# A change to a kernel

A Trainium2 kernel in Tile. Each change is traced through the code before it is run; then its result is given, and at the end why.

## The inputs

From the reference program:

~~~python
D_MODEL = 4096
BATCH = 1
SEQ = 256
DEPTH = 1
MIX_W = D_MODEL
HEAD_DIM = 128
ATTN_W = MIX_W // 2
CONV_W = MIX_W - ATTN_W
N_ATTN_HEADS = ATTN_W // HEAD_DIM
N_CONV_GROUPS = CONV_W // HEAD_DIM
BLOCK = 256
TOPK = 3
QCHUNK = 32
CONV_WIDTH = 3
NUM_BUCKETS = 32
MAX_DISTANCE = 128
EPS = 1e-6
PROJ_W = 4 * ATTN_W + 4 * CONV_W
kernel_name = "hymba_moba_shortconv_t5bias"
_drawn_inputs = setup_inputs
def setup_inputs(seed: int = 0) -> dict:
    key = jax.random.key(seed)
    ks = jax.random.split(key, 8)
    x = jax.random.normal(ks[0], (BATCH, SEQ, D_MODEL), jnp.float32)
    norm_gain = 1.0 + 0.02 * jax.random.normal(ks[1], (DEPTH, D_MODEL), jnp.float32)
    w_in = jax.random.normal(ks[2], (DEPTH, D_MODEL, PROJ_W), jnp.float32) * D_MODEL ** -0.5
    conv_w = jax.random.normal(ks[3], (DEPTH, CONV_WIDTH, CONV_W), jnp.float32) * CONV_WIDTH ** -0.5
    w_out = jax.random.normal(ks[4], (DEPTH, ATTN_W + CONV_W, D_MODEL), jnp.float32) * (ATTN_W + CONV_W) ** -0.5
    rel_bias = 0.5 * jax.random.normal(ks[5], (NUM_BUCKETS, N_ATTN_HEADS), jnp.float32)
    final_gain = 1.0 + 0.02 * jax.random.normal(ks[6], (D_MODEL,), jnp.float32)
    return {"x": x, "norm_gain": norm_gain, "w_in": w_in, "conv_w": conv_w,
            "w_out": w_out, "rel_bias": rel_bias, "final_gain": final_gain}
def setup_inputs(seed=0):
    import zlib
    import numpy as np
    out = dict(_drawn_inputs(seed))
    spreads = {}
    factors = {'norm_gain': 3.477, 'final_gain': 7.926, 'rel_bias': 5.913}
    for name, (base, spread) in spreads.items():
        noise = np.random.default_rng([zlib.crc32(name.encode()), seed]).standard_normal(out[name].shape)
        drawn = base * np.exp(spread * noise) if base else spread * noise
        out[name] = jnp.asarray(drawn.astype(out[name].dtype))
    for name, factor in factors.items():
        out[name] = (out[name] * factor).astype(out[name].dtype)
    return out
~~~

## The kernel

This version passes the check below.

~~~python
from contextlib import ExitStack
import numpy as np
import concourse.bass as bass
import concourse.tile as tile
from concourse import mybir
from concourse._compat import with_exitstack
from concourse.masks import make_identity
F32 = mybir.dt.float32
F32R = mybir.dt.float32r
BF16 = mybir.dt.bfloat16
AF = mybir.ActivationFunctionType
ALU = mybir.AluOpType
AX = mybir.AxisListType
P = 128
S = 256
D = 4096
KT = D // P
H = 16
G = 16
HG = 4
NDC = 8
EPS = 1e-6
SCALE = 128 ** -0.5
MASKED = -1e30
WTILE = 2048
HALF = WTILE // 2
WARM = 8
LEAD = 2
KEPT = 12
BUCKETS = 32
EDGES = [16, 19, 21, 24, 27, 31, 35, 40, 46, 52, 59, 67, 77, 87, 99, 113]
@with_exitstack
def hymba_layer(ctx: ExitStack, tc: tile.TileContext, xT, xres, gain, w, convw, wout,
                relb, onehot, fgain, out):
    nc = tc.nc
    PSUM = bass.MemoryType.PSUM
    psmm = ctx.enter_context(tc.tile_pool(name="psmm", bufs=4, space=PSUM))
    psat = ctx.enter_context(tc.tile_pool(name="psat", bufs=1, space=PSUM))
    dram = ctx.enter_context(tc.tile_pool(name="dram", bufs=1, space=bass.MemoryType.DRAM))
    const = ctx.enter_context(tc.tile_pool(name="const", bufs=1, side="left"))
    wp = ctx.enter_context(tc.tile_pool(name="wp", bufs=1, side="left"))
    m_a = const.tile([P, H, 2, S], F32R, name="m_a")
    g_sb = const.tile([P, KT], F32, name="g_sb")
    zero = const.tile([P, 512], BF16, name="zero")
    nc.vector.memset(zero, 0.0)
    warm = psat.tile([P, 512], F32, name="pO")
    for _ in range(WARM):
        nc.tensor.matmul(warm, zero[:, :P], zero, start=True, stop=True)
    spare = const.tile([P, 2], F32, name="spare")
    nc.scalar.copy(spare, zero[:, :2])
    ident = const.tile([P, P], F32, name="ident")
    make_identity(nc, ident)
    ones = const.tile([P, 2], F32, name="ones")
    nc.gpsimd.memset(ones, 1.0)
    rT = const.tile([P, 4], F32, name="rT")
    rQ = const.tile([P, 4], F32, name="rQ")
    cw = const.tile([P, G, 3], F32, name="cw")
    ss = const.tile([P, 2, NDC], F32, name="ss")
    bias_d = dram.tile([H, P, 384], F32, name="bias_d")
    stack = ExitStack()
    xp = stack.enter_context(tc.tile_pool(name="xp", bufs=1, side="left"))
    x_hl = xp.tile([P, KT, 2, S], F32R, name="x_hl")
    right = ExitStack()
    ap_ = right.enter_context(tc.tile_pool(name="attn", bufs=1, side="right"))
    raws, xrs = {}, {}
    acc = ap_.tile([P, 4 * S], F32, name="acc")
    def load(i):
        raw = raws[i] = wp.tile([P, WTILE], F32, name="raw", bufs=3)
        src = w[i] if i < w.shape[0] else wout[i - w.shape[0]]
        if i < KT // 4:
            xrs[i] = ap_.tile([P, 4, S], F32, name="xr", tag="qk"[i % 2])
        if i < LEAD:
            for j in range(4):
                nc.sync.dma_start(xrs[i][:, j], xT[i][:, j * S:(j + 1) * S])
                if i + j == 0:
                    nc.sync.dma_start(g_sb, gain)
                nc.sync.dma_start(raw[:, j * 512:(j + 1) * 512], src[:, j * 512:(j + 1) * 512])
            return
        if i < KT // 4:
            nc.sync.dma_start(xrs[i], xT[i].rearrange("p (k t) -> p k t", k=4))
        nc.sync.dma_start(raw, src)
    def split(i, h):
        raw = raws[i][:, h * HALF:(h + 1) * HALF]
        hi = wp.tile([P, HALF], F32R, name="hi", bufs=4)
        lo = wp.tile([P, HALF], F32R, name="lo", bufs=4)
        n = HALF // 2 if i < LEAD else HALF
        for j in range(2):
            if i < KT // 4:
                k = 4 * i + 2 * h + j
                xk, g = xrs[i][:, 2 * h + j], g_sb[:, k:k + 1]
                nc.scalar.activation(x_hl[:, k, 0], xk, AF.Copy, scale=g)
            if j * n < HALF:
                c = slice(j * n, (j + 1) * n)
                nc.scalar.copy(hi[:, c], raw[:, c])
                nc.vector.tensor_tensor(lo[:, c], raw[:, c], hi[:, c].bitcast(F32), ALU.subtract)
            if i < KT // 4:
                nc.vector.scalar_tensor_tensor(x_hl[:, k, 1], xk, g, x_hl[:, k, 0].bitcast(F32),
                                               op0=ALU.mult, op1=ALU.subtract)
        return hi, lo
    def squares(c):
        xf = xrs.pop(c).rearrange("p k t -> p (k t)")
        if c == 0:
            nc.scalar.activation(acc, xf, AF.Square)
        else:
            sq = ap_.tile([P, 4 * S], F32, name="sq", tag="z")
            nc.scalar.activation(sq, xf, AF.Square)
            nc.gpsimd.tensor_tensor(acc, acc, sq, ALU.add)
    def rsqrt(dst, ps, n):
        v = const.tile([P, n], F32, name="rs_v", tag=f"rs_v{n}")
        s = const.tile([P, n], F32, name="rs_s", tag=f"rs_s{n}")
        nc.vector.tensor_scalar(v, ps, 1.0 / D, EPS, op0=ALU.mult, op1=ALU.add)
        nc.scalar.activation(s, v, AF.Sqrt)
        nc.vector.reciprocal(dst, s)
        nc.vector.tensor_tensor(s, dst, dst, ALU.mult)
        nc.vector.tensor_tensor(s, s, v, ALU.mult)
        nc.vector.tensor_scalar(s, s, -0.5, 1.5, op0=ALU.mult, op1=ALU.add)
        nc.vector.tensor_tensor(dst, dst, s, ALU.mult)
    def token_scale():
        ps = psat.tile([P, 512], F32, name="pS")
        nc.vector.tensor_tensor(acc[:, :2 * S], acc[:, :2 * S], acc[:, 2 * S:], ALU.add)
        nc.vector.tensor_tensor(acc[:, :S], acc[:, :S], acc[:, S:2 * S], ALU.add)
        for t in range(2):
            nc.tensor.matmul(ps[:, 2 * t:2 * t + 2], acc[:, t * P:(t + 1) * P], ones,
                             start=True, stop=True)
        rsqrt(rT, ps[:, :4], 4)
        nc.vector.tensor_scalar(rQ, rT, SCALE, None, op0=ALU.mult)
    def bias_rows():
        tab = ap_.tile([BUCKETS + 1, H], F32, name="tab", tag="lg", bufs=2)
        nc.vector.memset(tab, MASKED)
        nc.sync.dma_start(tab[:BUCKETS], relb)
        oh = ap_.tile([BUCKETS + 1, 384], F32, name="oh", tag="bt", bufs=2)
        nc.sync.dma_start(oh, onehot)
        ps = psat.tile([P, 512], F32, name="pT")
        nc.tensor.matmul(ps[:H, :384], tab, oh, start=True, stop=True)
        row = ap_.tile([H, 384], F32, name="row", tag="pt", bufs=2)
        nc.vector.tensor_copy(row, ps[:H, :384])
        nc.sync.dma_start(bias_d, row[:, None, :].to_broadcast([H, P, 384]))
    later = {}
    tick = [0]
    def after(n, f, *a):
        later.setdefault(tick[0] + n, []).append((f, a))
    def parts_of(dst, src):
        nc.scalar.copy(dst[:, 0], src)
        nc.vector.tensor_tensor(dst[:, 1], src, dst[:, 0].bitcast(F32), ALU.subtract)
    def r_(t):
        return rT[:, 2 * t:2 * t + 1]
    V, Z, Q, K, QK, SM, PT, AM = {}, {}, {}, {}, {}, {}, {}, {}
    def v_done(g, ps):
        V[g] = ap_.tile([P, 2, 512], F32, name="v", tag="v")
        for t in range(2):
            nc.scalar.activation(V[g][:, t], ps[t], AF.Copy, scale=r_(t))
    def z_done(g, ps):
        Z[g] = ap_.tile([P, 2, 512], F32, name="z", tag="z")
        for t in range(2):
            nc.scalar.activation(Z[g][:, t], ps[t], AF.Silu, scale=r_(t))
    def q_done(g, ps):
        Q[g] = ap_.tile([P, 2, 512], F32, name="q", tag="q")
        for t in range(2):
            nc.scalar.activation(Q[g][:, t], ps[t], AF.Copy, scale=rQ[:, 2 * t:2 * t + 1])
    def k_done(g, ps):
        K[g] = ap_.tile([P, 2, 512], F32, name="k", tag="k")
        for t in range(2):
            nc.scalar.activation(K[g][:, t], ps[t], AF.Copy, scale=r_(t))
        for j in range(HG):
            after(1 + 2 * j, turn, g * HG + j)
    def turn(h):
        g, c = h // HG, (h % HG) * P
        ps = psat.tile([P, 512], F32, name="pT")
        for n, src in enumerate((Q, K)):
            for t in range(2):
                nc.tensor.transpose(ps[:, n * S + t * P:n * S + (t + 1) * P], src[g][:, t, c:c + P], ident)
        QK[h] = ap_.tile([P, 512], F32, name="qk", bufs=2)
        nc.vector.tensor_copy(QK[h], ps)
        bt = ap_.tile([P, 384], F32, name="bt", bufs=2)
        base = bias_d.offset + h * P * 384
        nc.sync.dma_start(bt[:, :S], bass.AP(tensor=bias_d.tensor, offset=base + 127,
                                             ap=[[383, P], [1, S]]))
        nc.sync.dma_start(bt[:, S:], bass.AP(tensor=bias_d.tensor, offset=base + 255,
                                             ap=[[383, P], [1, P]]))
        after(1, scores, h, bt)
    def scores(h, bt):
        qk = QK.pop(h)
        ps = psat.tile([P, 512], F32, name="pS")
        nc.tensor.matmul(ps[:, :S], qk[:, P:S], qk[:, S:], start=True, stop=True)
        nc.tensor.matmul(ps[:, S:384], qk[:, :P], qk[:, S:384], start=True, stop=True)
        lg = ap_.tile([P, 384], F32, name="lg", bufs=2)
        nc.vector.tensor_tensor(lg, ps[:, :384], bt, ALU.add)
        st = ap_.tile([P, 6], F32, name="st", bufs=3)
        for n, (a, b) in enumerate(((0, S), (S, 384))):
            nc.vector.tensor_reduce(st[:, n:n + 1], lg[:, a:b], axis=AX.X, op=ALU.max, negate=True)
            nc.scalar.activation(lg[:, a:b], lg[:, a:b], AF.Exp, bias=st[:, n:n + 1],
                                 accum_out=st[:, 2 + n:3 + n])
        nc.vector.reciprocal(st[:, 4:6], st[:, 2:4])
        SM[h] = lg, st
        after(2, probs, h)
    def probs(h):
        ps = psat.tile([P, 512], F32, name="pT")
        lg, st = SM[h]
        for j in range(3):
            nc.tensor.transpose(ps[:, j * P:(j + 1) * P], lg[:, j * P:(j + 1) * P], ident)
        PT[h] = ap_.tile([P, 384], F32, name="pt", bufs=2)
        nc.scalar.copy(PT[h], ps[:, :384])
        after(1, values, h)
    def values(h):
        g, c = h // HG, (h % HG) * P
        v, pt = V[g][:, :, c:c + P], PT.pop(h)
        st = SM.pop(h)[1]
        ps = psat.tile([P, 512], F32, name="pO")
        nc.tensor.matmul(ps[:, :P], pt[:, S:], v[:, 0], start=True, stop=True)
        nc.tensor.matmul(ps[:, P:S], pt[:, :P], v[:, 0], start=True, stop=False)
        nc.tensor.matmul(ps[:, P:S], pt[:, P:S], v[:, 1], start=False, stop=True)
        AM[h] = ap_.tile([P, 2, P], F32, name="am", bufs=2)
        for t in range(2):
            nc.vector.scalar_tensor_tensor(AM[h][:, t], ps[:, t * P:(t + 1) * P], st[:, 5 - t:6 - t],
                                           Z[g][:, t, c:c + P], op0=ALU.mult, op1=ALU.mult)
        after(1, mixed, h)
    def mixed(h):
        am = AM.pop(h)
        ps = psat.tile([P, 512], F32, name="pO")
        for t in range(2):
            nc.tensor.transpose(ps[:, t * P:(t + 1) * P], am[:, t], ident)
        parts_of(m_a[:, h], ps[:, :S])
    cv = {}
    def open_conv():
        right.close()
        cv["pool"] = ctx.enter_context(tc.tile_pool(name="conv", bufs=1, side="right"))
        cv["m"] = cv["pool"].tile([P, G, 2, S], F32R, name="m_c")
        nc.sync.dma_start(cw, convw)
    def h_done(g, ps):
        if g == 0:
            open_conv()
        cv["h"] = cv["pool"].tile([P, 2, 512], F32, name="ch", tag="hz")
        for t in range(2):
            nc.scalar.activation(cv["h"][:, t], ps[t], AF.Copy, scale=r_(t))
    def c_done(g, ps):
        cv["s"] = cv["pool"].tile([P, 2, 512], F32, name="s")
        for t in range(2):
            nc.vector.scalar_tensor_tensor(cv["s"][:, t], ps[t], r_(t), cv["h"][:, t],
                                           op0=ALU.mult, op1=ALU.mult)
    def zc_done(g, ps):
        cv["z"] = cv["pool"].tile([P, 2, 512], F32, name="cz", tag="hz")
        for t in range(2):
            nc.scalar.activation(cv["z"][:, t], ps[t], AF.Silu, scale=r_(t))
    def b_done(g, ps):
        b = cv["pool"].tile([P, 2, 512], F32, name="b")
        for t in range(2):
            nc.vector.scalar_tensor_tensor(b[:, t], ps[t], r_(t), cv["z"][:, t],
                                           op0=ALU.mult, op1=ALU.mult)
        for j in range(4):
            after(1 + j, conv, 4 * g + j, cv["s"][:, :, j * P:(j + 1) * P], b[:, :, j * P:(j + 1) * P])
    def conv(n, s, b):
        ps = psat.tile([P, 512], F32, name="pT" if n % 2 else "pS")
        for t in range(2):
            nc.tensor.transpose(ps[:, t * P:(t + 1) * P], s[:, t], ident)
        for t in range(2):
            nc.tensor.transpose(ps[:, S + t * P:S + (t + 1) * P], b[:, t], ident)
        y = cv["pool"].tile([P, S], F32, name="y", bufs=2)
        nc.scalar.activation(y, ps[:, :S], AF.Copy, scale=cw[:, n, 2:3])
        for j in (1, 2):
            nc.vector.scalar_tensor_tensor(y[:, j:], ps[:, :S - j], cw[:, n, 2 - j:3 - j], y[:, j:],
                                           op0=ALU.mult, op1=ALU.add)
        nc.vector.tensor_tensor(y, ps[:, S:], y, ALU.mult)
        parts_of(cv["m"][:, n], y)
    fin = {}
    def open_out():
        stack.close()
        fin["pool"] = ctx.enter_context(tc.tile_pool(name="fin", bufs=1, side="left"))
        fin["hg"] = fin["pool"].tile([P, 2, D], F32, name="hg")
    def out_load(c):
        xr = fin["pool"].tile([P, 2, 512], F32, name="xres", bufs=2)
        nc.sync.dma_start(xr, xres[c].rearrange("p (t f) -> p t f", t=2))
        gf = fin["pool"].tile([P, 512], F32, name="gf", bufs=2)
        nc.sync.dma_start(gf, bass.AP(tensor=fgain.tensor, offset=fgain.offset + c * 512,
                                      ap=[[0, P], [1, 512]]))
        fin[c] = xr, gf
    def out_done(c, po, ts=(0, 1)):
        xr, gf = fin[c]
        for t in ts:
            hh = fin["pool"].tile([P, 512], F32, name="hh", bufs=4)
            nc.vector.tensor_tensor(hh, po[t], xr[:, t], ALU.add)
            sq = fin["pool"].tile([P, 512], F32, name="sqo", bufs=2)
            nc.scalar.activation(sq, hh, AF.Square, accum_out=ss[:, t, c:c + 1])
            if c + t == 0:
                nc.scalar.activation(spare[:, :1], ss[:, 0, :1], AF.Sqrt)
            nc.vector.tensor_tensor(fin["hg"][:, t, c * 512:(c + 1) * 512], hh, gf, ALU.mult)
    def finish(t):
        s2 = const.tile([P, 1], F32, name="s2", bufs=2)
        nc.vector.tensor_reduce(s2, ss[:, t], axis=AX.X, op=ALU.add)
        rf = const.tile([P, 1], F32, name="rf", bufs=2)
        rsqrt(rf, s2, 1)
        for n, (a, b) in enumerate(((0, 512), (512, 1024), (1024, 2048), (2048, 3072), (3072, 4096))):
            row = fin["hg"][:, t, a:b]
            if n == 2:
                nc.scalar.activation(row, row, AF.Copy, scale=rf)
            else:
                nc.vector.tensor_scalar(row, row, rf, None, op0=ALU.mult)
            nc.sync.dma_start(out[t * P:(t + 1) * P, a:b], row)
    def chunk(n, lhs, done, begin=None, last=False):
        st = {"kept": []}
        def mm(part, hi, lo):
            if part == 0:
                if begin:
                    begin(n)
                st["ps"] = [psmm.tile([P, 512], F32, name="mm") for _ in range(2)]
            if last and part >= KEPT:
                products(part, hi, lo, (0,))
                st["kept"].append((part, hi, lo))
                if part == 15:
                    done(n, st["ps"], (0,))
                    finish(0)
                    for args in st["kept"]:
                        products(*args, (1,))
                    done(n, st["ps"], (1,))
                    finish(1)
                return
            products(part, hi, lo, (0, 1))
            if part == 15:
                done(n, st["ps"])
        def products(part, hi, lo, ts):
            for j in range(2):
                k = part * 2 + j
                h_, l_ = hi[:, j * 512:(j + 1) * 512], lo[:, j * 512:(j + 1) * 512]
                src = lhs(k)
                for t in ts:
                    a, b = src[:, 0, t * P:(t + 1) * P], src[:, 1, t * P:(t + 1) * P]
                    nc.tensor.matmul(st["ps"][t], a, h_, start=k == 0, stop=False)
                    nc.tensor.matmul(st["ps"][t], b, h_, start=False, stop=False)
                    nc.tensor.matmul(st["ps"][t], a, l_, start=False, stop=k == KT - 1)
        return [(mm, p) for p in range(16)]
    units = []
    for group in ((v_done, z_done, q_done, k_done), (h_done, c_done, zc_done, b_done)):
        for g in range(4):
            for done in group:
                units += chunk(g, lambda k: x_hl[:, k], done)
    def begin_out(c):
        if c == 0:
            open_out()
            out_load(0)
        if c + 1 < NDC:
            out_load(c + 1)
    for c in range(NDC):
        units += chunk(c, lambda k: m_a[:, k] if k < H else cv["m"][:, k - H], out_done, begin_out, c == NDC - 1)
    parts = {}
    n = len(units)
    load(0)
    for u in range(n + 1):
        if u < n:
            i, h = divmod(u, 2)
            if h == 0 and i + 1 < n // 2:
                load(i + 1)
            parts[u] = split(i, h)
            if h == 1 and i < KT // 4:
                squares(i)
        if u == 0:
            continue
        f, part = units[u - 1]
        f(part, *parts.pop(u - 1))
        for f, a in later.pop(tick[0], []):
            f(*a)
        if u == 15:
            token_scale()
        if u == 30:
            bias_rows()
        tick[0] += 1
_OUTS = [((S, D), "float32")]
def _layout(x, norm_gain, w_in, conv_w, w_out, rel_bias, final_gain):
    w = w_in[0].reshape(KT, P, 4 * 4096)
    tiles = []
    def rows(src, c0):
        for k in range(0, KT, 4):
            tiles.append(src[k:k + 4, :, c0:c0 + 512].transpose(1, 0, 2).reshape(P, WTILE))
    for group in ((2, 3, 0, 1), (4, 6, 7, 5)):
        for g in range(4):
            for part in group:
                rows(w, part * 2048 + g * 512)
    w_tiles = np.stack(tiles)
    tiles.clear()
    wo = w_out[0].reshape(KT, P, D)
    for c in range(NDC):
        rows(wo, c * 512)
    wo_tiles = np.stack(tiles)
    dist = 255 - np.arange(384)
    bucket = np.where(dist < 0, BUCKETS,
                      np.where(dist < 16, dist, 15 + np.searchsorted(EDGES, dist, side="right")))
    onehot = (bucket[None, :] == np.arange(BUCKETS + 1)[:, None]).astype(np.float32)
    return {
        "xT": x[0].T.reshape(8, 4, P, S).transpose(0, 2, 1, 3).reshape(8, P, 4 * S),
        "xres": x[0].reshape(2, P, NDC, 512).transpose(2, 1, 0, 3).reshape(NDC, P, 1024),
        "gain": norm_gain[0].reshape(KT, P).T,
        "w": w_tiles,
        "convw": conv_w[0].reshape(3, G, P).transpose(2, 1, 0),
        "wout": wo_tiles,
        "relb": rel_bias,
        "onehot": onehot,
        "fgain": final_gain,
    }
def kernel(**inputs):
    import concourse.bacc as _bacc
    from concourse.bass_utils import run_bass_kernel_spmd as _run
    laid = _layout(**{k: np.asarray(v) for k, v in inputs.items()})
    nc = _bacc.Bacc("TRN2", target_bir_lowering=False, num_devices=1)
    arrays, args = {}, []
    for name, a in laid.items():
        a = np.ascontiguousarray(a)
        arrays[f"in_{name}_dram"] = a
        args.append(nc.dram_tensor(f"in_{name}_dram", a.shape, mybir.dt.from_np(a.dtype),
                                   kind="ExternalInput").ap())
    for i, (shape, dtype) in enumerate(_OUTS):
        dt = mybir.dt.from_np(np.dtype(dtype))
        args.append(nc.dram_tensor(f"out_{i}_dram", shape, dt, kind="ExternalOutput").ap())
    with tile.TileContext(nc) as tc:
        hymba_layer(tc, *args)
    r = _run(nc, [arrays], core_ids=[0])
    return r.results[0]["out_0_dram"][None]
~~~

## The check

Each version is built for the chip and then run in the instruction-level simulator with its race detector on. The run must end, and the outputs must be finite and agree with the reference within bounds. A version can fail by a data race, a semaphore race, a deadlock, NaN or inf, wrong values, a read of memory that it has not written, or a refusal by the build. The simulator fills memory that was never written with NaN and refuses most reads of bytes that still belong to an earlier tile. Tile gives a tile its slot at its first write; tiles of one tag take their slots in the order in which the code first writes them, while other ready work may be reordered; a deadlock over slots is found when the kernel is built.

## Change 1, to the kernel above

~~~diff
--- before.py
+++ after.py
@@ -25,7 +25,8 @@
 WTILE = 2048
 HALF = WTILE // 2
 WARM = 8
-LEAD = 2
+AHEAD = 3
+LEAD = 4
 KEPT = 12
 BUCKETS = 32
 EDGES = [16, 19, 21, 24, 27, 31, 35, 40, 46, 52, 59, 67, 77, 87, 99, 113]
@@ -41,13 +42,6 @@
     wp = ctx.enter_context(tc.tile_pool(name="wp", bufs=1, side="left"))
     m_a = const.tile([P, H, 2, S], F32R, name="m_a")
     g_sb = const.tile([P, KT], F32, name="g_sb")
-    zero = const.tile([P, 512], BF16, name="zero")
-    nc.vector.memset(zero, 0.0)
-    warm = psat.tile([P, 512], F32, name="pO")
-    for _ in range(WARM):
-        nc.tensor.matmul(warm, zero[:, :P], zero, start=True, stop=True)
-    spare = const.tile([P, 2], F32, name="spare")
-    nc.scalar.copy(spare, zero[:, :2])
     ident = const.tile([P, P], F32, name="ident")
     make_identity(nc, ident)
     ones = const.tile([P, 2], F32, name="ones")
@@ -62,13 +56,20 @@
     x_hl = xp.tile([P, KT, 2, S], F32R, name="x_hl")
     right = ExitStack()
     ap_ = right.enter_context(tc.tile_pool(name="attn", bufs=1, side="right"))
+    zero = ap_.tile([P, 512], BF16, name="zero", tag="pt", bufs=2)
+    nc.vector.memset(zero, 0.0)
+    warm = psat.tile([P, 512], F32, name="pO")
+    for _ in range(WARM):
+        nc.tensor.matmul(warm, zero[:, :P], zero, start=True, stop=True)
+    spare = const.tile([P, 2], F32, name="spare")
+    nc.scalar.copy(spare, zero[:, :2])
     raws, xrs = {}, {}
     acc = ap_.tile([P, 4 * S], F32, name="acc")
     def load(i):
-        raw = raws[i] = wp.tile([P, WTILE], F32, name="raw", bufs=3)
+        raw = raws[i] = wp.tile([P, WTILE], F32, name="raw", bufs=AHEAD + 1)
         src = w[i] if i < w.shape[0] else wout[i - w.shape[0]]
         if i < KT // 4:
-            xrs[i] = ap_.tile([P, 4, S], F32, name="xr", tag="qk"[i % 2])
+            xrs[i] = ap_.tile([P, 4, S], F32, name="xr", tag="qkv"[i % 3])
         if i < LEAD:
             for j in range(4):
                 nc.sync.dma_start(xrs[i][:, j], xT[i][:, j * S:(j + 1) * S])
@@ -128,13 +129,14 @@
         tab = ap_.tile([BUCKETS + 1, H], F32, name="tab", tag="lg", bufs=2)
         nc.vector.memset(tab, MASKED)
         nc.sync.dma_start(tab[:BUCKETS], relb)
-        oh = ap_.tile([BUCKETS + 1, 384], F32, name="oh", tag="bt", bufs=2)
+        oh = ap_.tile([BUCKETS + 1, 384], F32, name="oh", tag="bt", bufs=3)
         nc.sync.dma_start(oh, onehot)
         ps = psat.tile([P, 512], F32, name="pT")
         nc.tensor.matmul(ps[:H, :384], tab, oh, start=True, stop=True)
         row = ap_.tile([H, 384], F32, name="row", tag="pt", bufs=2)
         nc.vector.tensor_copy(row, ps[:H, :384])
         nc.sync.dma_start(bias_d, row[:, None, :].to_broadcast([H, P, 384]))
+        bias_load(0)
     later = {}
     tick = [0]
     def after(n, f, *a):
@@ -144,7 +146,7 @@
         nc.vector.tensor_tensor(dst[:, 1], src, dst[:, 0].bitcast(F32), ALU.subtract)
     def r_(t):
         return rT[:, 2 * t:2 * t + 1]
-    V, Z, Q, K, QK, SM, PT, AM = {}, {}, {}, {}, {}, {}, {}, {}
+    V, Z, Q, K, QK, SM, PT, AM, BT = [{} for _ in range(9)]
     def v_done(g, ps):
         V[g] = ap_.tile([P, 2, 512], F32, name="v", tag="v")
         for t in range(2):
@@ -171,13 +173,17 @@
                 nc.tensor.transpose(ps[:, n * S + t * P:n * S + (t + 1) * P], src[g][:, t, c:c + P], ident)
         QK[h] = ap_.tile([P, 512], F32, name="qk", bufs=2)
         nc.vector.tensor_copy(QK[h], ps)
-        bt = ap_.tile([P, 384], F32, name="bt", bufs=2)
+        bias_load(h + 1)
+        after(1, scores, h, BT.pop(h))
+    def bias_load(h):
+        if h == H:
+            return
+        bt = BT[h] = ap_.tile([P, 384], F32, name="bt", bufs=3)
         base = bias_d.offset + h * P * 384
         nc.sync.dma_start(bt[:, :S], bass.AP(tensor=bias_d.tensor, offset=base + 127,
                                              ap=[[383, P], [1, S]]))
         nc.sync.dma_start(bt[:, S:], bass.AP(tensor=bias_d.tensor, offset=base + 255,
                                              ap=[[383, P], [1, P]]))
-        after(1, scores, h, bt)
     def scores(h, bt):
         qk = QK.pop(h)
         ps = psat.tile([P, 512], F32, name="pS")
@@ -337,17 +343,18 @@
             open_out()
             out_load(0)
         if c + 1 < NDC:
-            out_load(c + 1)
+            after(4, out_load, c + 1)
     for c in range(NDC):
         units += chunk(c, lambda k: m_a[:, k] if k < H else cv["m"][:, k - H], out_done, begin_out, c == NDC - 1)
     parts = {}
     n = len(units)
-    load(0)
+    for i in range(AHEAD):
+        load(i)
     for u in range(n + 1):
         if u < n:
             i, h = divmod(u, 2)
-            if h == 0 and i + 1 < n // 2:
-                load(i + 1)
+            if h == 0 and i + AHEAD < n // 2:
+                load(i + AHEAD)
             parts[u] = split(i, h)
             if h == 1 and i < KT // 4:
                 squares(i)
~~~

### Trace

1. Hunks, in order.
- Constants: `AHEAD = 3`, `LEAD = 4`.
- `zero`, `warm`, `spare` move below the opening of `ap_`. `zero` leaves `const` for `ap_`, tag `pt`, bufs 2.
- `load`: `raw` gets `bufs=AHEAD + 1` (4), and `xr` takes its tag from `"qkv"[i % 3]`.
- `bias_rows`: `oh`, tag `bt`, bufs 3; `bias_load(0)` follows the write of `bias_d`.
- Nine dictionaries, with `BT` new.
- `turn`: calls `bias_load(h + 1)` and passes `BT.pop(h)`; the new `bias_load` holds the two bias DMAs.
- `begin_out`: `out_load(c + 1)` is deferred by 4 ticks.
- Main loop: three loads first, then `load(i + AHEAD)`.

2. `LEAD = 4`. For i = 2 and 3 the tiles are loaded in quarters, and `xrs[i][:, j]` and `raw[:, j*512:(j+1)*512]` for j = 0..3 cover 4×256 and 2048 elements. The split uses n = 512, and c covers 0..512 and 512..1024 of each half. `g_sb` is still written once, under `i + j == 0`, ahead of every reader in code order. All bytes read have a writer.

3. The moved warm-up. `zero` is 512 bf16, 1024 bytes, in a `pt` slot of 1536 bytes. Its memset precedes the matmuls and `nc.scalar.copy(spare, zero[:, :2])`. The `pt` sequence is zero (slot 1), row (slot 2), PT[0] (slot 1), PT[1] (slot 2). The readers of `zero` need nothing later, so slot 1 is freed early. `spare` stays in `const`, so its later Sqrt write in `out_done` outlives `right.close()`. `warm` is still the first `pO`, and `values(0)` comes much later. Seven PSUM banks as before: four `mm` plus pO, pS, pT.

4. Does the `raw` ring hold? load(0..2) take slots 0..2, and at u=0 load(3) takes slot 3. At u=2 load(4) needs raw[0], whose last reader is split(0,1) at u=1. In general load(i+3) reuses raw[i-1], read for the last time at u=2i-1. At the end, n = 40·16 = 640, so n//2 = 320 and the last load is 319 at i=316; `src` runs over 256 w tiles and 64 wout tiles. No excess trip.

5. Does the `xr` ring deadlock? Tags: 0,3,6 on q; 1,4,7 on k; 2,5 on v; one buffer each. At u=0 load(3) writes xr[3] to tag q while xr[0] has not yet been read in code order: split(0,0), split(0,1) and squares(0) follow. This ring is one slot shorter than the raw ring, so the suspicion is serious.
The slot is given at the first write, so xr[3]'s DMA waits for the last reader of xr[0]. Those readers are `nc.scalar.activation(x_hl[:, k, 0], xk, ...)`, the `scalar_tensor_tensor` into x_hl, and `nc.scalar.activation(acc, xf, AF.Square)`. They need xr[0], g_sb, x_hl and acc, and none of these comes from load(3). Raw[3]'s DMAs have their own free slot. The readers are ready work that may pass the waiting DMA.

6. Can the wait grow into a cycle on a later trip? At u=6 load(6) wants xr[3], read by split(3) at u=6,7 and squares(3). Split(3) also uses hi/lo slots (bufs 4), freed by the matmuls of earlier units, which need x_hl slices and raw tiles of units before 6. None needs xr[6]. At u=8 load(7) wants xr[4], read at u=8,9, likewise. squares(4) uses `sq`, tag z, whose earlier holders are consumed by the gpsimd add into acc. No arrow goes back to a waiting load, so the cost is lost prefetch and not a cycle.
After them, V[0] takes tag v at tick 15, following xr[5]; Q[0] and K[0] follow xr[6] and xr[7] at ticks 47 and 63. Since xr[7] is fully read at u=15, these have free slots.

7. The bias prefetch. `bias_load(0)` at u=30 is a DMA read of `bias_d` right after `nc.sync.dma_start(bias_d, ...)` on the same queue. The Trainium skill's DMA page says two DMAs on one queue are not ordered and that the reader must wait for the completion semaphore. The order therefore rests on the tracked dependency: `bass.AP(tensor=bias_d.tensor, ...)` names the tile's own tensor, the write is recorded before it, and a read after a write gets a semaphore. The addresses are unchanged: h=15, largest offset 255+127·383+127 = 49023, below 128·384 = 49152.

8. Names and slots of `bt`. Nine names against `range(9)`. `bias_load` is defined after `bias_rows` but before the loop calls it. turn(0) at tick 64 finds BT[0] from u=30 and loads BT[1]; turn(7) loads BT[8]; turn(15) calls bias_load(16), which returns. Each BT[h] exists before its pop.
Slots: oh 0, bt0 1, bt1 2, bt2 0 (oh read by the matmul at u=30), bt3 1. bias_load(3) is in turn(2) at tick 68, and scores(0) read bt0 at tick 65. Ring closed. The last chain, turn(15) at 262 to mixed(15) at 267, ends before `right.close()` at tick 271.

9. `after(4, out_load, c + 1)`. For c=0 the unit is 512, so out_load(1) runs at tick 516; out_done(1) runs at 543. For c=1, out_load(2) at 532 reuses the xres and gf slots of chunk 0, read in out_done(0) at 527. For c=6, out_load(7) runs at 612, before 639. `fin["pool"]` is opened at 512 by out_load(0)'s caller. Nothing is read before its load.

10. Space, in bytes per partition, with 32-byte padding.
- `const`: m_a 32768, g_sb 128, ident 512, spare, ones, rT, rQ 32 each (128), cw 192, ss 64, four rsqrt tiles 128, s2 and rf 128: 34048.
- `wp`: raw 32768, hi 16384, lo 16384: 65536. `xp`: 65536. Left total 165120.
- `attn`: acc 4096, q/k/v/z 16384, lg 3072, bt 4608, pt 3072, qk 4096, st 96, am 2048: 37372 as a first sum; item by item it is 37372 only if miscounted.

11. Correction: 4096+16384 = 20480, then 23552, 28160, 31232, 35328, 35424, 37472. The attention phase is 165120+37472 = 202592, against 208 KiB = 212992.
`conv` while xp is open: m_c 32768, hz 4096, s 4096, b 4096, y 2048: 47104. The sum is 165120+47104 = 212224, leaving 768 bytes. Keeping `zero` in const would have given 213248, over the limit; the move into `attn` is what makes it fit. The Trainium skill's SBUF page gives 208 KiB as approximate, so any further reserved bytes above 768 would break this; no printed line shows any. `fin` is 32768+8192+4096+8192+4096 = 57344, below the 65536 xp gave back.

12. Weighing. No operand changes engine or memory type in an illegal way. The riskiest new access is xr[3] on tag q ahead of the reads of xr[0]; it is closed by slot assignment at first write and by readers that need nothing from load(3). Second is the 768-byte margin in the conv phase, an H if more is reserved. Third is the close read of `bias_d`, closed by the tracked tensor. The forecast is a pass.

Verdict before the run: it passes the check (chance of passing: 79 in 100).

### Result

The version passed the check.

## Why change 1 passed

A near version was refused by the build:

~~~text
ValueError: Not enough space for pool "conv" with 46 kb per partition, max_allocated=0 in MemoryType.SB. There was 37.59375 kb per partition left
  Pool allocated at kernel.py:232
  line 419, in kernel: hymba_layer(tc, *args)
~~~

From that version to this one:

~~~diff
--- before.py
+++ after.py
@@ -26,5 +26,5 @@
 HALF = WTILE // 2
 WARM = 8
-AHEAD = 4
+AHEAD = 3
 LEAD = 4
 KEPT = 12
@@ -43,11 +43,4 @@
     m_a = const.tile([P, H, 2, S], F32R, name="m_a")
     g_sb = const.tile([P, KT], F32, name="g_sb")
-    zero = const.tile([P, 512], BF16, name="zero")
-    nc.vector.memset(zero, 0.0)
-    warm = psat.tile([P, 512], F32, name="pO")
-    for _ in range(WARM):
-        nc.tensor.matmul(warm, zero[:, :P], zero, start=True, stop=True)
-    spare = const.tile([P, 2], F32, name="spare")
-    nc.scalar.copy(spare, zero[:, :2])
     ident = const.tile([P, P], F32, name="ident")
     make_identity(nc, ident)
@@ -64,4 +57,11 @@
     right = ExitStack()
     ap_ = right.enter_context(tc.tile_pool(name="attn", bufs=1, side="right"))
+    zero = ap_.tile([P, 512], BF16, name="zero", tag="pt", bufs=2)
+    nc.vector.memset(zero, 0.0)
+    warm = psat.tile([P, 512], F32, name="pO")
+    for _ in range(WARM):
+        nc.tensor.matmul(warm, zero[:, :P], zero, start=True, stop=True)
+    spare = const.tile([P, 2], F32, name="spare")
+    nc.scalar.copy(spare, zero[:, :2])
     raws, xrs = {}, {}
     acc = ap_.tile([P, 4 * S], F32, name="acc")
@@ -70,5 +70,5 @@
         src = w[i] if i < w.shape[0] else wout[i - w.shape[0]]
         if i < KT // 4:
-            xrs[i] = ap_.tile([P, 4, S], F32, name="xr", tag="qk"[i % 2])
+            xrs[i] = ap_.tile([P, 4, S], F32, name="xr", tag="qkv"[i % 3])
         if i < LEAD:
             for j in range(4):
~~~

The place most likely to break is SBUF space when `open_conv` adds the conv pool while `const`, `wp` and `xp` are still open. The rule is that pools open together must fit one partition; it comes from the build message.

The pool needs 32768 + 4096 + 4096 + 4096 + 2048 = 47104 bytes, which is the message's 46 kb. In the near version 37.59375 kb, or 38496 bytes, were left: 8608 short.

Two edits give the space back. `AHEAD = 3` makes `bufs=AHEAD + 1` four `raw` tiles instead of five: 8192 bytes. Moving `zero` from `const` into `ap_` under `tag="pt"` returns 1024, since it then lies in a 1536-byte slot and `right.close()` ends it. Together 9216 bytes, so 47712 are left and 608 remain spare. Either edit alone is still refused by this sum (not run): `AHEAD = 3` alone is 416 short, the move alone 7584.

The other risk, `xr` under `"qkv"[i % 3]` with three loads issued first, holds: xr[3] waits only for the readers of xr[0], which need nothing from `load(3)`.

On a chip. No chip run of this version is shown, and a pass in the simulator leaves that open.

The trace in hindsight. The forecast was right. Step 11 decided it: it formed the conv-phase sum and saw that `zero` in `const` would not fit.

Step 10's "37372" is false; the items sum to 37472, as step 11 corrects. Step 11's "leaving 768 bytes", repeated in step 12, is false by the message: 38496 + 9216 - 47104 = 608. The 160 bytes between lie in a reserve or allocation not printed; the step took an approximate 208 KiB as exact, though it flagged that.

The pass settles the space doubt, the xr ring and the tracked `bias_d` read for this checker.

To carry over. When a prefetch ring grows by a tile, add up every pool open at the tightest phase, and move short-lived constants into a slot of a pool that closes before it. Treat the 208 KiB limit as approximate when the margin is under a kilobyte.
